# A change to a kernel

A Trainium2 kernel in Tile. Each change is traced through the code before it is run; then its result is given, and at the end why.

## The inputs

From the reference program:

~~~python
D_MODEL = 1024
BATCH = 1
SEQ = 512
DEPTH = 1
EPS = 1e-6
A_HEAD_DIM = 64
A_HEADS_PER_GROUP = 4
A_GROUPS = ((128, 1), (512, 4), (2048, 16))
A_HEADS = A_HEADS_PER_GROUP * len(A_GROUPS)
A_WIDTH = A_HEADS * A_HEAD_DIM
A_OUT = A_HEADS_PER_GROUP * A_HEAD_DIM
A_ROT_DIM = A_HEAD_DIM // 4
A_ROPE_THETA = 500000.0
B_HEADS = 8
B_NOPE = 64
B_ROPE = 32
B_QK = B_NOPE + B_ROPE
B_V = 64
B_Q_RANK = 512
B_KV_RANK = 256
B_ROPE_THETA = 10000.0
B_BLOCK = 128
B_OUT = B_HEADS * B_V
D_FF = 4 * D_MODEL
IN_A = 3 * A_WIDTH
IN_B = B_Q_RANK + B_KV_RANK + B_ROPE
IN_G = 2 * D_MODEL
IN_TOTAL = IN_A + IN_B + IN_G
CHUNK = 64
Q_BLOCK = 128
NEG_BIG = -1e30
EXP_CLIP = 60.0
D_MIX = D_MODEL
N_MIXERS = 4
GROUP_W = D_MIX // N_MIXERS
S5_CH = 16
S5_GROUPS = GROUP_W // S5_CH
S5_STATE = 64
S5_DT_MIN = 1e-3
S5_DT_MAX = 1e-1
HG_HEADS = 4
HG_DH = GROUP_W // HG_HEADS
FOX_HEADS = 4
FOX_DH = GROUP_W // FOX_HEADS
ML_HEADS = 4
ML_DH = GROUP_W // ML_HEADS
ML_CONV = 4
F32 = jnp.float32
def setup_inputs(seed=0):
    out = dict(first_inputs(seed))
    for name, value in second_inputs(seed + 1).items():
        if name != "x":
            out[name + "_2"] = value
    return out
def setup_inputs(seed=0):
    import zlib
    import numpy as np
    out = dict(_drawn_inputs(seed))
    spreads = {}
    factors = {'b_gate': 7.981,
     's5_lambda_re_2': 64.0,
     's5_c_re_2': 2.726,
     'mix_gain_2': 5.301,
     'ln_mix_pre_2': 3.481,
     'ln_mix_post_2': 4.694,
     'ln_ffn_pre_2': 4.369,
     'ln_ffn_post_2': 22.994,
     's5_b_re_2': 2.791,
     's5_b_im_2': 2.947,
     's5_c_im_2': 5.696}
    for name, (base, spread) in spreads.items():
        noise = np.random.default_rng([zlib.crc32(name.encode()), seed]).standard_normal(out[name].shape)
        drawn = base * np.exp(spread * noise) if base else spread * noise
        out[name] = jnp.asarray(drawn.astype(out[name].dtype))
    for name, factor in factors.items():
        out[name] = (out[name] * factor).astype(out[name].dtype)
    return out
~~~

## The kernel

This version passes the check below. Parts that the changes do not touch are left out, as marked.

~~~python
import math
from contextlib import ExitStack, contextmanager
import numpy as np
import concourse.bass as bass
import concourse.tile as tile
from concourse import mybir
from concourse._compat import with_exitstack
F32 = mybir.dt.float32
F32R = mybir.dt.float32r
BF16 = mybir.dt.bfloat16
U32 = mybir.dt.uint32
I32 = mybir.dt.int32
AF = mybir.ActivationFunctionType
OP = mybir.AluOpType
AX = mybir.AxisListType
D = 1024
T = 512
# ... lines 18 to 26 stand in the diff
    u = {}
    qkv = {"q": 0, "k": 768, "v": 1536}
    def rows(k0, n):
        return [128 * (k0 + i) for i in range(n)]
# ... lines 31 to 57 left out
    def grouped(nm, w, sizes):
        for g, n in enumerate(sizes):
            k0 = sum(sizes[:g])
            if g in SEVEN.get(nm, ()):
# ... lines 62 to 65 left out
            elif g + 1 < len(sizes):
# ... lines 67 to 73 left out
    grouped("ff2", "w_ff2", FF1)
    for nm, c0 in (("s5u", 0), ("hq", 256), ("hf", 512), ("fq", 1280), ("fk", 1536), ("mq", 2052), ("mk", 2308)):
        for m in range(2):
            u[nm, m] = ("w_in_2", rows(0, 8), list(range(c0 + 128 * m, c0 + 128 * m + 128)))
    for nm, c0 in (("hi", 768), ("hg", 1024), ("fv", 1792), ("mv", 2564), ("mo", 2820)):
# ... lines 79 to 87 left out
    grouped("down", "w_ffn_down_2", FF2)
    return u
UNITS = _units()
# ... lines 91 to 96 left out
PV = {}
# ... lines 98 to 104 left out
GV = ("norm_mix_post", "norm_mlp_post", "ln_mix_post_2", "ln_ffn_post_2")
# ... lines 106 to 187 left out
def program(ctx: ExitStack, tc: tile.TileContext, A, out):
    nc = tc.nc
    PE, ACT, DVE, POOL = nc.tensor, nc.scalar, nc.vector, nc.gpsimd
# ... lines 191 to 193 left out
    cp = ctx.enter_context(tc.tile_pool(name="cst", bufs=1))
    wpool = ctx.enter_context(tc.tile_pool(name="w", bufs=1))
    gpool = ctx.enter_context(tc.tile_pool(name="glob", bufs=1))
    psum = ctx.enter_context(tc.tile_pool(name="ps", bufs=1, space=bass.MemoryType.PSUM))
    dram = ctx.enter_context(tc.tile_pool(name="scr", bufs=1, space=bass.MemoryType.DRAM))
# ... lines 199 to 201 left out
    def phase(name, **bufs):
        with ExitStack() as st:
            CTX.bufs = bufs
            for a, n in (("cp", "c"), ("sp", "s"), ("up", "u")):
                setattr(CTX, a, st.enter_context(tc.tile_pool(name=f"{n}_{name}", bufs=1, reuse_waits="tile")))
            yield
    def u(nm="u", dt=F32, tag="u"):
        if tag in GLOBAL:
            return gpool.tile([128, 512], dt, name=nm, tag=tag, bufs=GLOBAL[tag])
        return CTX.up.tile([128, 512], dt, name=nm, tag=tag, bufs=CTX.bufs[tag])
    def acc():
        return psum.tile([128, 512], F32, name="acc", tag="acc", bufs=4)
# ... lines 214 to 217 left out
    def small(n, nm="s", bufs=8, p=128):
        return CTX.sp.tile([p, n], F32, name=nm, tag=f"s{nm}", bufs=bufs)
    pv = cp.tile([128, NPV], F32, name="pv")
# ... lines 221 to 223 left out
    cst = cp.tile([128, nr], F32, name="cstt")
# ... lines 225 to 228 left out
    identb = cp.tile([128, 128], BF16, name="identb")
    def pvc(k, i=0, n=1):
        o, _ = PV[k]
        return pv[:, o + i:o + i + n]
    def wload(keys, pieces=1, between=None, eng=DVE):
        tiles = []
        for key in keys:
            _, r, c = UNITS[key]
            n = len(r) * len(c)
            new = lambda nm, dt, bufs: wpool.tile([128, 1024], dt, name=nm, tag=nm, bufs=bufs)[:, 0:n]
            tiles.append((new("wraw", F32, WB[0]), new("whi", F32R, WB[1]), new("wlo", F32R, WB[1]),
                          UOFF[key], n, len(r)))
# ... lines 241 to 257 left out
    def wtile(keys, eng=DVE):
        return ktiles([wload([key], eng=eng)[0] for key in keys])
    def wrows(nm, n, eng=DVE):
        return ktiles([wload([(nm, h)], eng=eng)[0] for h in range(len(TMK[n]))], 0, n)
    def mm3(ps, w, x, first, last):
        PE.matmul(ps, lhsT=w[0], rhs=x[0], start=first, stop=False)
        PE.matmul(ps, lhsT=w[0], rhs=x[1], start=False, stop=False)
        PE.matmul(ps, lhsT=w[1], rhs=x[0], start=False, stop=last)
# ... lines 266 to 278 left out
    def lin(ps, w, xs, ts=ALL, ks=None):
# ... lines 280 to 282 left out
    def lin_fm(xs, keys, eng=DVE):
        ps = acc()
# ... lines 285 to 307 left out
    def layer(ms, keys, xs, sink, first=0, carry=None):
        n = len(xs)
        head, body = ms[:first], ms[first:]
        mm = lambda ps, w, k, ts: lambda: mm3(ps, w[k], (xs[k][0][:, ts], xs[k][1][:, ts]), k == 0, k == n - 1)
        if head:
            before, pre = carry
            A, B = head[:(len(head) + 1) // 2], head[(len(head) + 1) // 2:]
            half = lambda i: (ops if i in spare else acc)()[:, 0:256]
            spare = (3, 4, 8, 9)
            with in_order(mybir.EngineType.PE):
                ps, ws = {}, {}
                def run(ms, h, hooks):
                    for m in ms:
                        if m not in ws:
                            ws[m] = wtile(keys(m))
                        ps[m, h] = half(len(ps))
                    woven([mm(ps[m, h], ws[m], k, HALF[h]) for k in range(n) for m in ms], hooks)
                def sinks(ms, h):
                    for m in ms:
                        sink(m, ps[m, h], HALF[h])
                def rows(h, *ms):
                    if pre.R:
                        pre.spread(h)
                        for a in ms:
                            sinks(a, h)
                hooks = {1 + 4 * b: [f] for b, f in enumerate(pre.turns(before, 1))}
                run(A, 0, {})
                if not pre.R:
                    sinks(A, 0)
                run(B, 0, {7: [lambda: rows(0, A)], **hooks})
                sinks(B, 0)
                run(B, 1, {8: [lambda: rows(1)]})
                if not pre.R:
                    sinks(B, 1)
                run(A, 1, {})
                sinks(head if pre.R else A, 1)
        for m in body:
            sink(m, lin_fm(xs, keys(m)), ALL)
# ... lines 346 to 348 left out
    def output(nm, xs, post, nxt, ahead=None, late=None):
# ... lines 350 to 367 left out
    class Fill:
        def __init__(self, lag=1):
            self.plan, self.later = [], [None] * lag
# ... lines 371 to 389 left out
    class SumSq:
        def __init__(self):
            self.t, self.seen, self.extra = None, set(), {}
        def add(self, src, ts=ALL, eng=None, keep=False):
            if self.t is None:
                self.t = gpool.tile([128, 512], F32, name="ss", tag="ss", bufs=2)
            n = (ts.start, ts.stop)
            if n == (0, T):
                if not self.seen:
                    self.seen = {(h.start, h.stop) for h in HALF}
                    ACT.activation(self.t, src, AF.Square)
                else:
                    for h in HALF:
                        self.add(src[:, h], h, eng)
            elif n not in self.seen:
                self.seen.add(n)
                ACT.activation(self.t[:, ts], src, AF.Square)
            else:
                s = gpool.tile([128, 256], F32, name="sq", tag="sq", bufs=2)
                ACT.activation(s, src, AF.Square)
                if keep:
                    self.extra.setdefault(ts.start, []).append(s)
                else:
                    (eng or DVE).tensor_tensor(self.t[:, ts], self.t[:, ts], s, op=OP.add)
# ... lines 414 to 430 left out
        for _ in steps:
# ... lines 432 to 462 left out
        ps = mps()
# ... lines 464 to 467 left out
    class Post:
        def __init__(self, gk, old, new, tag):
            self.gk, self.old, self.new, self.tag = gk, old, new, tag
            self.ys = [[u("y", tag="h") for _ in range(2)] for _ in range(4)]
            small_ = lambda nm, n: cp.tile([128, n], F32, name=nm, tag=nm, bufs=2)
            self.ms, self.r = small_("mspost", 8), small_("rpost", 4)
            self.pre = None
            self.hs = {}
            self.p = {}
# ... lines 477 to 491 left out
        def seven(self, g, i, j, ps):
            if g == 0 and j == 0:
                if i in (2, 6):
                    t = gpool.tile([128, D], F32, name="hr", tag="hr", bufs=2)
                    ts = [t[:, 0:512], t[:, 512:1024]]
                elif i == 7:
                    ts = [u("p7", tag="g") for _ in range(2)]
                else:
                    r, f = {1: (0, 0), 3: (0, 1), 4: (2, 0), 5: (2, 1)}[i]
                    ts = [self.ys[r + t][f] for t in range(2)]
                self.p[i] = ts
            s = self.p[i][j]
            if g == 0:
                ACT.copy(s, ps)
            else:
                DVE.tensor_tensor(s, ps, s, op=OP.add)
# ... lines 508 to 517 left out
        def sink(self, j, f, ps, part=False):
# ... lines 519 to 524 left out
        def load(self, j):
            self.hs[j] = gpool.tile([128, D], F32, name="hr", tag="hr", bufs=2)
            nc.sync.dma_start(out=self.hs[j], in_=self.old[128 * j:128 * j + 128])
# ... lines 528 to 544 left out
        ACT.activation(junk, src, AF.Square, scale=D ** -0.5, accum_out=dst)
# ... lines 546 to 550 left out
    class Pre:
        def __init__(self, gk):
            self.gk = gk
            self.xs = [(u("xh", F32R, tag="xs"), u("xl", F32R, tag="xs")) for _ in range(KD)]
            self.ms = cp.tile([128, 8], F32, name="mspre", tag="mspre", bufs=2)
            self.r = cp.tile([128, 4], F32, name=f"r_{gk}")
            self.R = None
        def turns(self, post, h):
            def piece(b):
                tp = mps()
# ... lines 561 to 591 left out
        eng.tensor_tensor(X, t1, t2, op=OP.add)
    def tokpick(j):
        return lambda a: a[:, 128 * j:128 * j + 128]
    def mix1(new):
# ... lines 596 to 601 left out
        xs = []
# ... lines 603 to 667 left out
        po = Post("norm_mix_post", A["xt"], new, "u")
# ... lines 669 to 671 left out
    def mixers1(xs, zs, r_tm, rho, RX, rp, maskb):
# ... lines 673 to 690 left out
        def proj_v(g):
            n = 288 if g == 0 else 256
            us = wrows(f"Av{g}", n)
            for j in range(4):
# ... lines 695 to 704 left out
                if g == 0:
# ... lines 706 to 708 left out
                    def turn(kp=kp, j=j):
                        tp = mps()
# ... lines 711 to 715 left out
        def proj_qk(g):
# ... lines 717 to 720 left out
            for j in range(4):
# ... lines 722 to 726 left out
                def turn(j=j, t=t):
                    tp = mps().rearrange("p (a x) -> p a x", a=4)
# ... lines 729 to 750 left out
        def proj_qr():
            us = ktiles([wunit("uqr")], 0, 256)
            for j in range(4):
# ... lines 754 to 759 left out
                tv = t.rearrange("p (h d) -> p h d", h=8)
                for hs in (slice(0, 4), slice(4, 8)):
                    rope(tv[:, hs], rp("ropeB", j, 64), 32, DVE)
                def turn(j=j, t=t):
                    tp = mps()
# ... lines 765 to 798 left out
        class ItemA:
            def __init__(self, g, j0, e):
                self.g, self.j0, self.e = g, j0, e
                self.step = 2 if g else 1
                self.js = range(j0, j0 + self.step)
                self.nb = len(self.blocks(j0))
                self.W = sum(x[1] for x in self.blocks(j0))
# ... lines 806 to 813 left out
            def products(self):
                g, j0, W, step = self.g, self.j0, self.W, self.step
# ... lines 816 to 825 left out
                for jj, j in enumerate(self.js):
                    k0 = self.blocks(j)[0][0]
                    for a in range(2):
                        PE.matmul(Sv[:, jj, a], lhsT=QKV[g]["q"][a][rr, 128 * j:128 * j + 128],
                                  rhs=QKV[g]["k"][a][rr, k0:k0 + W], start=False,
                                  stop=(jj == step - 1 and a == 1))
                        yield
            def scores(self, other):
                for _ in zip(self.products(), other.products()):
# ... lines 835 to 837 left out
            def softmax(self):
                g, j0, e, W, step, Sv = self.g, self.j0, self.e, self.W, self.step, self.Sv
                Pv = self.view(self.P, 1)[:, :, :, 0, 0:W]
                s = stv[g]
                nm = s[:, j0:j0 + step, e:4:2]
# ... lines 843 to 852 left out
            def turn(self):
                tp, self.PT = mps(), u("PT")
                Pv = self.view(self.P, 1)
                tpv, PTv = (self.view(x, self.nb) for x in (tp, self.PT))
                for jj, j in enumerate(self.js):
                    for a in range(2):
                        for b, (c0, w, _) in enumerate(self.blocks(j)):
                            o = c0 - self.blocks(j)[0][0]
                            PE.transpose(tpv[0:w, jj, a, b], Pv[:, jj, a, 0, o:o + w], ident)
                cpy = DVE.tensor_copy if self.e == 0 else ACT.copy
                if self.W == 128 * self.nb:
                    cpy(self.PT, tp)
                else:
                    for b, (c0, w, _) in enumerate(self.blocks(self.j0)):
                        cpy(PTv[0:w, 0, :, b], tpv[0:w, 0, :, b])
            def out(self):
# ... lines 869 to 871 left out
                po = pos[g, jp].rearrange("p (j h d) -> p j h d", j=2, h=4)
                PTv = self.view(self.PT, self.nb)
                for jj, j in enumerate(self.js):
                    for a in range(2):
                        h = 2 * a + e
                        for b, (c0, w, v) in enumerate(self.blocks(j)):
                            PE.matmul(po[:, j % 2, h], lhsT=PTv[0:w, jj, a, b],
                                      rhs=QKV[g]["v"][v][0:w, 64 * h:64 * h + 64], start=(b == 0),
                                      stop=(b == self.nb - 1))
                if e and self.js[-1] % 2:
                    (ACT.copy if jp else DVE.tensor_copy)(OG[g, jp], pos[g, jp])
        def weights_a():
# ... lines 884 to 894 left out
            for g in range(3):
                DVE.tensor_tensor(w[:, :, g], M, sv[:, :, g, 0:4], op=OP.subtract)
# ... lines 897 to 903 left out
            for (g, jp), o in OG.items():
                x = 4 * (g > 0) + 2 * jp
                ov = o.rearrange("p (j h d) -> p j h d", j=2, h=4)
                POOL.tensor_tensor(ov, ov, w[:, x:x + 2, g, :, None].to_broadcast([128, 2, 4, 64]), op=OP.mult)
# ... lines 908 to 918 left out
        zero = CTX.cp.tile([128, 1], BF16, name="zero")
        POOL.memset(zero, 0.0)
        class ItemB:
            def __init__(self, p, i, e):
                self.p, self.i, self.e = p, i, e
# ... lines 924 to 938 left out
            def turn(self):
                tp, self.PT = mps(), u("PT")
                for kt in range(4):
                    PE.transpose(tp[:, 128 * kt:128 * kt + 128], self.P[:, 128 * kt:128 * kt + 128], ident)
                (ACT.copy if self.e else DVE.tensor_copy)(self.PT, tp)
            def out(self):
# ... lines 945 to 951 left out
                po = pos["b", p]
                for kt in range(4):
                    for f, PT in enumerate((last_pt[0], self.PT)):
                        h = 2 * p + f
                        PE.matmul(po[64 * f:64 * f + 64, 128 * i:128 * i + 128],
                                  lhsT=VB[kt][:, 64 * h:64 * h + 64], rhs=PT[:, 128 * kt:128 * kt + 128],
                                  start=False, stop=(i == 3 and kt == 3))
                if i == 3:
                    OB.append(split(po, nm="ob", tag="h"))
        hb = CTX.cp.tile([128, 16], F32, name="hb")
        DVE.tensor_scalar(hb, pvc("b_gate", 0, 16), 0.5, None, op0=OP.mult)
        gates = {}
        def gate(m, tag):
# ... lines 965 to 970 left out
            ACT.activation(gt, gt, AF.Tanh, scale=0.5, bias=hb[:, m:m + 1])
# ... lines 972 to 1019 left out
    class Pairs:
        def __init__(self, nm, sizes):
            self.a, self.n, self.first, self.ops, m = {}, {}, {}, {}, 0
            self.mark = None
            self.of = {}
            for g, n in enumerate(sizes):
                if g in SEVEN[nm]:
                    self.of.update({m + i: (g, i // 2) for i in range(n)})
                m += n
        def add(self, m, a, ts):
            if m not in self.of:
                return False
            p = self.of[m]
            self.a.setdefault(p, {})[m] = a
            self.n[p] = self.n.get(p, 0) + ts.stop - ts.start
            if self.n[p] == 2 * T:
                a = self.a.pop(p)
                self.pair(p, *(a[m] for m in sorted(a)))
# ... lines 1038 to 1044 stand in the diff
            POOL.tensor_tensor(y[:, t1], b[:, t0], x[:, t1], op=OP.subtract)
            if p[1] == 0:
                self.first[p[0]] = u("a0h", F32R, tag="g"), u("a0l", F32R, tag="g")
            a0 = tuple(t[:, HALF[p[1]]] for t in self.first[p[0]])
            ACT.copy(a0[0], a[:, t0])
            DVE.tensor_tensor(a0[1], a[:, t0], a0[0].bitcast(F32), op=OP.subtract)
            bs, xs, ys = (split(t, tag="g", nm="pr") for t in (b, x, y))
            half = lambda s, t: tuple(v[:, t] for v in s)
# ... lines 1053 to 1059 stand in the diff
            o = UOFF[(nm, g), r, f]
            with tc.issue_after(pairs.mark):
                nc.sync.dma_start(out=W[r, f], in_=A["wp"][o:o + 128 * 1024].rearrange("(p n) -> p n", p=128))
        A0, B0, B1, t = W[0, 0], W[1, 0], W[1, 1], W[0, 1]
        def parts(raw):
            hi, lo = (wpool.tile([128, 1024], F32R, name=n, tag=n, bufs=WB[1]) for n in ("whi", "wlo"))
            ACT.copy(hi, raw)
            DVE.tensor_tensor(lo, raw, hi.bitcast(F32), op=OP.subtract)
            return [(hi[:, 512 * i:512 * i + 512], lo[:, 512 * i:512 * i + 512]) for i in range(2)]
# ... lines 1069 to 1080 stand in the diff
        for i, w in weights():
            for j in range(2):
                ps = ops() if i == 7 else acc()
                for k in range(2):
                    xh, xl = pairs.ops[g, k][i]
# ... lines 1086 to 1107 stand in the diff
                continue
            hs = [hid[m] for m in ms]
            if g + 1 < len(sizes):
                for f in range(2):
                    ws = ktiles([wload([((nm, g), f, i)])[0] for i in range(n // 2)], 0, 512)
                    for j in range(4):
                        ps = acc()
                        woven(by_token(ps, hs, ws, j, range(n), n), {})
                        post.part(g, j, f, ps)
            else:
                post.gains()
                wk = [wload([((nm, g), k)])[0] for k in range(n)]
                ws = [ktiles(wk, 512 * f, 512) for f in range(2)]
                with in_order(mybir.EngineType.PE):
                    for j in range(4):
                        pss = acc(), acc()
                        steps = [by_token(pss[f], hs, ws[f], j, range(n), n) for f in range(2)]
                        if nxt is None and j == 3:
                            woven(steps[0], {})
                            post.sink(j, 0, pss[0], True)
                            woven(steps[1], {})
                            post.sink(j, 1, pss[1], True)
                        else:
                            turn = {3 + b: [t] for b, t in enumerate(nxt.turns(post, 0))} if j == 3 else {}
                            woven([st for pair in zip(*steps) for st in pair], turn)
                            for f in range(2):
                                post.sink(j, f, pss[f], True)
                        post.done(j, nxt)
            n0 += n
# ... lines 1137 to 1147 stand in the diff
            ACT.activation(hi, a, AF.Square)
            POOL.tensor_tensor(a, a, a, op=OP.mult)
            DVE.tensor_tensor(lo, a, hi.bitcast(F32), op=OP.subtract)
        def stats():
            DVE.tensor_scalar(r2, both(pre.ms, slice(0, 4)), EPS, None, op0=OP.add)
            DVE.reciprocal(r2, r2)
            po.scaled(r2)
# ... lines 1155 to 1164 stand in the diff
        eng.tensor_tensor(t[1], ai, bi, op=OP.mult)
        eng.tensor_tensor(re, t[0], t[1], op=OP.subtract)
        eng.tensor_tensor(t[0], ar, bi, op=OP.mult)
# ... lines 1168 to 1173 stand in the diff
            nc.scalar.dma_start(out=p2, in_=A["p2"][:, 0:n5])
            def pc(k):
                o, n = P2OFF[k]
                return p2[:, o:o + n]
            sc = CTX.cp.tile([128, 32, 8], F32, name="s5s")
            ix = iter(range(32))
            self.nx = nx = lambda: sc[:, next(ix), :]
            lr, dt, mag, ang, w0, w1 = (nx() for _ in range(6))
# ... lines 1182 to 1192 left out
            for q, dst in ((0.25, uph[0]), (0.0, uph[1])):
                DVE.tensor_scalar(w0, ang, 1.0 / (2 * math.pi), q, op0=OP.mult, op1=OP.add)
                DVE.tensor_scalar(w0, w0, MAGIC, None, op0=OP.add)
                DVE.tensor_scalar(w0, w0, MAGIC, None, op0=OP.subtract)
# ... lines 1197 to 1202 left out
            self.pw = pw = [None] + [(nx(), nx()) for _ in range(4)]
# ... lines 1204 to 1224 left out
            DVE.tensor_tensor(w0, w0, w1, op=OP.subtract)
            DVE.tensor_tensor(cf[1], w0, den, op=OP.mult)
            self.b3 = lambda a, hb=None: (a if hb is None else a[:, 4 * hb:4 * hb + 4])[:, :, None].to_broadcast(
                [128, 8 if hb is None else 4, 16])
            v3 = lambda a: a.rearrange("p (b q) -> p b q", q=16)
            tmp = u("s5t", tag="s5")
            self.tq = [v3(tmp[:, 64 * i:64 * i + 64]) for i in range(4)]
            tb = u("s5b", tag="s5")
# ... lines 1233 to 1236 left out
            self.VM, self.CP = [[None] * 2, [None] * 2], [[None] * 2, [None] * 2]
            self.TM, self.RH = [None] * 2, [None] * 2
            self.CT = [[None] * 2, [None] * 2]
        def maps(self, hb):
# ... lines 1241 to 1247 stand in the diff
            def pad(dst, i, src, neg=False):
                d = dst.rearrange("p (b i e q) -> p b i e q", b=4, i=4, e=2)
                for e in range(2):
                    r = slice(64 * e, 64 * e + 64)
                    POOL.tensor_scalar(d[r, :, i, e, :], src[r], -1.0 if neg else 1.0, 0.0, op0=OP.mult, op1=OP.add)
            bb = [b[:, h4] for b in self.bb]
            cc = [c[:, h4] for c in self.cc]
            for i in range(4):
                if i == 3:
                    re, im = bb
                else:
                    re, im = tq[2:4]
                    cmul(re, im, b3(pw[3 - i][0], hb), b3(pw[3 - i][1], hb), *bb, tq[0:2])
# ... lines 1261 to 1264 left out
            for i in range(4):
                re, im = tq[2:4]
                cmul(re, im, b3(pw[i + 1][0], hb), b3(pw[i + 1][1], hb), *cc, tq[0:2])
# ... lines 1268 to 1281 stand in the diff
                o = kp_[0:32, 128 * b:128 * b + 128]
                for c in range(2):
                    PE.matmul(o[:, 0:32], lhsT=bl[c], rhs=C0[:, 128 * b + 32 * c:128 * b + 32 * c + 32],
                              start=(c == 0), stop=(c == 1))
                for c in range(2):
                    PE.matmul(o[:, 32:128], lhsT=bl[c], rhs=CP[c][:, 128 * b:128 * b + 96],
                              start=(c == 0), stop=(c == 1))
            ks = u("ks", tag="s5")
            kv = ks[0:32].rearrange("p (b x) -> p b x", b=4)
            DVE.tensor_copy(ks[0:32], kp_[0:32])
            dd = CTX.sp.tile([32, 128], F32, name="s5d", tag="s5d", bufs=1).rearrange("p (b x) -> p b x", b=4)
            od, _ = P2OFF["d"]
# ... lines 1294 to 1315 stand in the diff
                n = 1 << s_
                for hb in range(2):
                    src = [f(self.CT[c][hb])[:, :, 0:n] for c in range(2)]
                    dst = [f(self.CT[c][hb])[:, :, n:2 * n] for c in range(2)]
                    pb = [cur[c][:, 4 * hb:4 * hb + 4, None].to_broadcast([128, 4, n]) for c in range(2)]
                    cmul(*dst, *src, *pb, [f(t)[:, :, 0:n] for t in ts])
# ... lines 1322 to 1327 stand in the diff
        nc.gpsimd.dma_start(out=p2, in_=A["p2"][:, o2:ow])
        nc.gpsimd.dma_start(out=wglu, in_=A["p2"][:, ow:ow + 512])
        causal = CTX.cp.tile([128, 128], BF16, name="causal")
# ... lines 1331 to 1334 left out
        for n in (64, 128, 256):
            again[n] = CTX.cp.tile([128, T], F32, name=f"again{n}")
            POOL.memset(again[n], 1.0)
            POOL.memset(again[n][:, 0:T:n], 0.0)
# ... lines 1339 to 1341 left out
        pre = carry[1]
        pre.rows()
        xs, rt, RX = pre.xs, pre.r, pre.R
        first = {}
        def first_sink(key, ps, ts):
            if key not in first:
                first[key] = u(key[0])
            o, r = first[key][:, ts], RX[:, ts]
            if key[0] == "s5u":
                i4 = lambda a: a.rearrange("p (c i) -> p i c", i=4)
                c = slice(ts.start // 4, ts.stop // 4)
                o, ps, r = first[key].rearrange("p (i c) -> p i c", i=4)[:, :, c], i4(ps), i4(r)
            DVE.tensor_tensor(o, ps, r, op=OP.mult)
        layer([(nm, m) for nm in ("s5u", "hf", "hq") for m in range(2)], lambda key: [key], xs, first_sink,
              first=HEAD, carry=carry)
        rh = CTX.cp.tile([128, 4], F32, name="rh2")
        DVE.tensor_scalar(rh, rt, 0.5, None, op0=OP.mult)
        with in_order(mybir.EngineType.PE):
            Y, NC, ahead = mixers2(xs, rt, rh, RX, first, s5, p2, pc, wglu, causal, hm, again)
        po, nxt = Post("ln_mix_post_2", old, new, "u"), Pre("ln_ffn_pre_2")
        output("out2", Y, po, nxt, ahead, lambda: NC.end(1))
        return po, nxt
    def mixers2(xs, rt, rh, RX, first, s5, p2, pc, wglu, causal, hm, again):
        def fm(nm, m, sink, eng=DVE):
            w, ps = wtile([(nm, m)], eng), acc()
# ... lines 1367 to 1369 left out
            sink(m, ps)
            yield
        def tm(nm, sink, n=256, eng=DVE):
            us = wrows(nm, n, eng)
            for j in range(4):
                ps = acc()
                lin_tm(ps[:, 0:n], xs, tokpick(j), us, 0, n)
                sink(j, ps)
# ... lines 1378 to 1384 left out
        def two(nm, tag="u"):
# ... lines 1386 to 1393 left out
        for mt in range(2):
            UB.append(u("ub", tag="h"))
            sd = dram.tile([128, 512], F32, name="sd", tag="sd", bufs=2)
# ... lines 1397 to 1399 left out
        def s5_in(hb):
            v = []
            for c in range(2):
                ps = ops()
                for b in range(4):
                    PE.matmul(ps[:, 128 * b:128 * b + 128], lhsT=s5.VM[c][hb][:, 128 * b:128 * b + 128],
                              rhs=UB[hb][:, 128 * b:128 * b + 128], start=True, stop=True)
                v.append(ps)
            C, S = s5.CT[0][hb], s5.CT[1][hb]
            t = [u("s5w", tag="h") for _ in range(4)]
# ... lines 1410 to 1413 left out
            POOL.tensor_tensor(t[0], t[0], t[1], op=OP.add)
            POOL.tensor_tensor(t[2], t[2], t[3], op=OP.subtract)
            DVE.tensor_tensor_scan(t[1], s5.RH[hb], t[0], 0.0, op0=OP.mult, op1=OP.add)
            DVE.tensor_tensor_scan(t[3], s5.RH[hb], t[2], 0.0, op0=OP.mult, op1=OP.add)
# ... lines 1418 to 1421 left out
            X = [u("s5x") for _ in range(2)]
            for x in X:
                POOL.memset(f4(x)[:, :, 0:1], 0.0)
            POOL.tensor_tensor(f4(X[0])[:, :, 1:128], f4(t[0])[:, :, 0:127], f4(t[2])[:, :, 0:127], op=OP.subtract)
            POOL.tensor_tensor(f4(X[1])[:, :, 1:128], f4(t[1])[:, :, 0:127], f4(t[3])[:, :, 0:127], op=OP.add)
            return X
        gf = []
        def s5_out(hb, X):
            ps = ops()
            for b in range(4):
                c_ = slice(128 * b, 128 * b + 128)
                PE.matmul(ps[:, c_], lhsT=s5.TM[hb][:, c_], rhs=UB[hb][:, c_], start=True, stop=False)
                PE.matmul(ps[:, c_], lhsT=s5.CP[0][hb][:, c_], rhs=X[0][:, c_], start=False, stop=False)
                PE.matmul(ps[:, c_], lhsT=s5.CP[1][hb][:, c_], rhs=X[1][:, c_], start=False, stop=True)
            g = u("gfi", tag="h")
            ACT.activation(g, ps, AF.Gelu_apprx_tanh)
            sd = dram.tile([128, 512], F32, name="sg", tag="sg", bufs=2)
# ... lines 1439 to 1441 left out
            nc.sync.dma_start(out=gf[hb], in_=sd)
# ... lines 1443 to 1458 left out
        def s5_end(r):
            RA = spread(r)
            hg_ = CTX.cp.tile([128, 2], F32, name="hgain")
            DVE.tensor_scalar(hg_, pvc("mix_gain_2", 0, 2), 0.5, None, op0=OP.mult)
            YA = []
            for m in range(2):
# ... lines 1465 to 1469 left out
                DVE.scalar_tensor_tensor(v(lo), y, g, v(hi).bitcast(F32), op0=OP.mult, op1=OP.subtract)
                YA.append((hi, lo))
            return YA
        def lower_bounds():
            lbt = CTX.cp.tile([128, 6], F32, name="lbt")
            lg = pvc("hgrn_lb_logits_2", 0, 2)
            DVE.tensor_tensor(lbt[:, 0:2], lg, lg, op=OP.subtract)
# ... lines 1477 to 1479 left out
            DVE.tensor_tensor(lbt[:, 2:4], lbt[:, 0:2], lbt[:, 0:2], op=OP.subtract)
# ... lines 1481 to 1485 left out
        def decay(m):
# ... lines 1487 to 1494 left out
            POOL.tensor_tensor(w, w, l1, op=OP.subtract)
# ... lines 1496 to 1501 left out
        def hscan(m, seg):
            b = u("hb")
            DVE.tensor_tensor_scan(b, again[seg], hf[m], 0.0, op0=OP.mult, op1=OP.add)
            return b
        def coarse(m):
# ... lines 1507 to 1509 left out
            for L in (256, 128, 64):
# ... lines 1511 to 1517 left out
                POOL.tensor_tensor(e4[:, :, 0], b4[:, :, 0], end[:, :, None].to_broadcast([128, n, L]),
                                   op=OP.subtract)
# ... lines 1520 to 1524 left out
        G = CTX.cp.tile([128, 4, 12], F32, name="G")
        _, HV = two("hv", "g")
# ... lines 1527 to 1529 left out
        LS2 = CTX.cp.tile([128, 4, 12], F32, name="LS2")
        CB = CTX.cp.tile([128, 4, 8], F32, name="CB")
        EM = CTX.cp.tile([128, 4, 4], F32, name="EM")
        def gates_log():
            LS = CTX.cp.tile([128, 4, 12], F32, name="LS")
# ... lines 1535 to 1537 left out
            return DVE.scalar_tensor_tensor(LS2, G, 0.0, LS, op0=OP.min, op1=OP.subtract)
# ... lines 1539 to 1580 left out
        def conv(half, lst):
            def sink(m, ps):
# ... lines 1583 to 1606 left out
        def fox_sink(nm):
            r1, r2, sg, sc = {"fq": (64, 96, 1.0, 0.125), "fk": (96, 64, -1.0, 1.0)}[nm]
            def sink(m, ps):
# ... lines 1610 to 1721 left out
        class Headnorm:
            def __init__(self, O, mul, extra, gi, nm):
                self.O, self.mul, self.extra, self.gi = O, mul, extra, gi
                self.res = [(u(nm + "h", F32R), u(nm + "l", F32R)) for _ in range(2)]
            def part(self, i):
                O = self.O[i]
# ... lines 1728 to 1740 left out
            def end(self, i):
                tp = mps()
# ... lines 1743 to 1775 left out
        def d_out(h, ST, po):
            for j in range(4):
                c0 = 130 * (j % 2) + 65 * (h % 2)
                for i in range(j + 1):
                    PE.matmul(po[j // 2][:, c0:c0 + 65], lhsT=ST[h, i][:, 128 * (j - i):128 * (j - i) + 128],
                              rhs=MV[i][:, h, :], start=(i == 0), stop=(i == j))
        def d_end(m, po, MO):
            for jb in range(2):
                pv_ = po[jb][:, 0:260].rearrange("p (j h d) -> p j h d", j=2, h=2)
# ... lines 1785 to 1803 left out
        def c_turn(i, h, P, PT):
            n = 128 * i + 128
            tp = mps()
            for kt in range(i + 1):
                PE.transpose(tp[:, 128 * kt:128 * kt + 128], P[i, h][:, 128 * kt:128 * kt + 128], ident)
            PT[i, h] = u("PT", tag="g")
            (ACT.copy if h % 2 else DVE.tensor_copy)(PT[i, h][:, 0:n], tp[:, 0:n])
        def c_out(i, h, PT, po):
            if h == 0:
                po[i] = ops()
            for kt in range(i + 1):
                PE.matmul(po[i][:, 64 * h:64 * h + 64], lhsT=PT[i, h][:, 128 * kt:128 * kt + 128],
                          rhs=FV[kt][:, 64 * h:64 * h + 64], start=(kt == 0), stop=(kt == i))
        def c_end(i, po, fl, FOj):
            DVE.reciprocal(fl[i], fl[i])
            DVE.tensor_tensor(FOj[i].rearrange("p (h d) -> p h d", h=4),
                              po[i][:, 0:256].rearrange("p (h d) -> p h d", h=4),
                              fl[i][:, :, None].to_broadcast([128, 4, 64]), op=OP.mult)
        plan.extend([tm("hi", hi_sink, 268), tm("mv", mv_sink), tm("fv", fv_sink)])
        plan.append(tm("hg", hg_sink))
        plan.extend([fm("mq", m, conv(0, mq)) for m in range(2)] + [fm("mk", m, conv(1, mk)) for m in range(2)])
        plan.extend([fm("fq", m, fox_sink("fq")) for m in range(2)] + [fm("fk", m, fox_sink("fk")) for m in range(2)])
        plan.append(tm("mo", mo_sink))
# ... lines 1827 to 1861 left out
        po = [ops(), ops()]
        reg = lambda j, h: po[j // 2][:, 256 * (j % 2) + 64 * h:256 * (j % 2) + 64 * h + 64]
# ... lines 1864 to 1884 left out
        HO, _ = two("ho", "h")
        for i in range(2):
# ... lines 1887 to 1893 left out
            (ACT.copy if i else DVE.tensor_copy)(HO[i], po[i])
        NB = Headnorm(HO, lambda o, i: DVE.tensor_tensor(o, o, SGt[i], op=OP.mult), rh, 2, "yb")
        YA = s5_end(r)
        fill(1)
        MO, _ = two("mo")
        ST, dpo = {}, {}
        half = CTX.cp.tile([128, 4], F32, name="half")
        POOL.memset(half, 0.5)
# ... lines 1902 to 1965 left out
    def ffn2(carry, old, new):
        pre = carry[1]
        pre.rows()
        R = pre.R
        hid, sil = {}, {}
        def sink(key, ps, ts):
            nm, m = key
# ... lines 1973 to 1981 left out
            if pairs.add(m, sil[m], ts):
                return
            if m not in hid:
                hid[m] = u("hidh", F32R, tag="g"), u("hidl", F32R, tag="g")
            hi, lo = (t[:, ts] for t in hid[m])
            ACT.copy(hi, a)
            DVE.tensor_tensor(lo, a, hi.bitcast(F32), op=OP.subtract)
        po, pairs = Post("ln_ffn_post_2", old, new, "u"), Pairs("down", FF2)
        groups(FF2, lambda m: [("gate", m), ("up", m)], pre.xs, sink, carry, "down", hid, po, None,
               [lambda: po.scaled(pre.r)], pairs)
    hd = [dram.tile([T, D], F32, name=f"hd{i}") for i in range(3)]
# ... lines 1993 to 2003 stand in the diff
    from concourse.bass_utils import run_bass_kernel_spmd
    arrays = pack(inputs)
    nc = bacc.Bacc("TRN2", target_bir_lowering=False, num_devices=1)
# ... lines 2007 to 2014 left out
~~~

## The check

Each version is built for the chip and then run in the instruction-level simulator with its race detector on. The run must end, and the outputs must be finite and agree with the reference within bounds. A version can fail by a data race, a semaphore race, a deadlock, NaN or inf, wrong values, a read of memory that it has not written, or a refusal by the build. The simulator fills memory that was never written with NaN and refuses most reads of bytes that still belong to an earlier tile. Tile gives a tile its slot at its first write; tiles of one tag take their slots in the order in which the code first writes them, while other ready work may be reordered; a deadlock over slots is found when the kernel is built. The race detector takes semaphore waits and drains, with what follows from them, as order. Queue order serves between TensorE's matmuls and transposes, except in the row-tile case below; on another engine it does not order a compute instruction's write after an earlier compute instruction's read, whatever the distance. It also counts as data races, when nothing orders them, two engines on one PSUM bank and 32-partition quadrant, reads included; two matmuls from different row tiles of one tiling mode into one bank and quadrant; and two Pool instructions in which different Q7 cores both read or both write the same 16 partitions, the cores being counted from each operand's start partition. A wait on an engine's compute instruction covers its earlier compute instructions. Most reads of SBUF or PSUM bytes last written under another tensor's name are refused, padding included.

## Change 1, to the kernel above

~~~diff
--- before.py
+++ after.py
@@ -18,9 +18,9 @@
 KD = D // 128
 EPS = 1e-6
 NEG = -1e30
-FF1 = (6, 6, 6, 6, 4, 4)
+FF1 = (4,) * 8
 FF2 = (4, 4, 4, 4, 2, 4)
-SEVEN = {"down": range(4)}
+SEVEN = {"ff2": range(7), "down": range(4)}
 TMK = {256: ((0, 4), (4, 4)), 268: ((0, 3), (3, 3), (6, 2)), 288: ((0, 3), (3, 3), (6, 2)),
        384: ((0, 2), (2, 2)), 512: ((0, 2),)}
 def _units():
@@ -1038,7 +1038,7 @@
             return True
         def pair(self, p, a, b):
             t0, t1 = HALF
-            x, y = u("sx"), u("sy")
+            x, y = u("sx", tag="sx"), u("sy", tag="sx")
             POOL.tensor_tensor(x[:, t0], a[:, t1], b[:, t1], op=OP.add)
             POOL.tensor_tensor(x[:, t1], x[:, t0], a[:, t0], op=OP.subtract)
             POOL.tensor_tensor(y[:, t0], a[:, t0], a[:, t1], op=OP.subtract)
@@ -1053,7 +1053,7 @@
             self.ops[p] = {1: a0, 2: half(bs, t0), 4: half(bs, t1), 5: half(xs, t0), 6: half(xs, t1),
                            7: half(ys, t0), 3: half(ys, t1)}
             self.mark = self.mark or last(mybir.EngineType.Activation)
-    def seven(nm, g, pairs, post):
+    def seven(nm, g, pairs, post, eng):
         W = {}
         for r, f in ((0, 0), (1, 0), (1, 1), (0, 1)):
             W[r, f] = CTX.up.tile([128, 1024], F32, name="wq", tag="wq", bufs=4)
@@ -1069,12 +1069,12 @@
         def weights():
             yield 1, parts(A0)
             yield 2, parts(B0)
-            POOL.tensor_tensor(t, B1, t, op=OP.subtract)
+            eng.tensor_tensor(t, B1, t, op=OP.subtract)
             yield 7, parts(t)
-            POOL.tensor_tensor(t, t, A0, op=OP.add)
+            eng.tensor_tensor(t, t, A0, op=OP.add)
             yield 6, parts(t)
-            POOL.tensor_tensor(B0, B0, t, op=OP.subtract)
-            POOL.tensor_tensor(t, B1, t, op=OP.subtract)
+            eng.tensor_tensor(B0, B0, t, op=OP.subtract)
+            eng.tensor_tensor(t, B1, t, op=OP.subtract)
             yield 4, parts(B0)
             yield 5, parts(t)
             yield 3, parts(B1)
@@ -1086,22 +1086,23 @@
                     c = slice(128 * j, 128 * j + 128)
                     mm3(ps, (xh[:, c], xl[:, c]), w[k], k == 0, k == 1)
                 post.seven(g, i, j, ps)
-    def groups(sizes, tiles, xs, sink, carry, nm, hid, post, nxt, between=(), pairs=None):
+    def groups(sizes, tiles, xs, sink, carry, nm, hid, post, nxt, between=(), pairs=None,
+               eng=POOL):
         n0 = 0
         lead = 0
         for g, n in enumerate(sizes):
             ms = list(range(n0, n0 + n))
             todo = [x for m in ms[lead:] for x in tiles(m)]
+            lead = 1 if g + 1 < len(sizes) else 0
+            todo += [x for m in range(n0 + n, n0 + n + lead) for x in tiles(m)]
             layer(todo, lambda key: [key], xs, sink, first=0 if g else HEAD, carry=carry)
-            lead = 1 if g + 1 < len(sizes) else 0
-            layer([x for m in range(n0 + n, n0 + n + lead) for x in tiles(m)], lambda key: [key], xs, sink)
             if g < len(between):
                 with ExitStack() as st:
                     for e in (mybir.EngineType.Pool, mybir.EngineType.DVE, mybir.EngineType.Activation):
                         st.enter_context(tc.issue_after(last(e)))
                     between[g]()
             if g in SEVEN.get(nm, ()):
-                seven(nm, g, pairs, post)
+                seven(nm, g, pairs, post, eng)
                 if g + 1 not in SEVEN[nm]:
                     post.joined()
                 n0 += n
@@ -1137,11 +1138,19 @@
     def ffn1(carry, old, new, s5):
         r2 = cp.tile([128, 4], F32, name="r2f")
         pre = carry[1]
-        hid = {}
+        hid, rel = {}, {}
         def sink(key, ps, ts):
             m = key[1]
+            if m in pairs.of:
+                if m not in rel:
+                    rel[m] = u("relu")
+                a = rel[m][:, ts]
+                ACT.activation(a, ps, AF.Relu)
+                ACT.activation(a, a, AF.Square)
+                pairs.add(m, rel[m], ts)
+                return
             if m not in hid:
-                hid[m] = u("hidh", F32R, tag="hid"), u("hidl", F32R, tag="hid")
+                hid[m] = u("hidh", F32R, tag="g"), u("hidl", F32R, tag="g")
             hi, lo = (t[:, ts] for t in hid[m])
             a = u("relu")[:, ts]
             ACT.activation(a, ps, AF.Relu)
@@ -1155,10 +1164,11 @@
             s5.scalars()
         maps = [s5.maps(hb) for hb in range(2)]
         step = lambda *ms: lambda: [next(m, None) for m in ms]
-        po = Post("norm_mlp_post", old, new, "hid")
+        po, pairs = Post("norm_mlp_post", old, new, "u"), Pairs("ff2", FF1)
         nxt = Pre("ln_mix_pre_2")
         groups(FF1, lambda m: [("ff1", m)], pre.xs, sink, carry, "ff2", hid, po, nxt,
-               [lambda: (stats(), step(maps[0])()), step(*maps), step(maps[1]), s5.tables])
+               [stats, step(maps[0]), step(maps[0]), step(maps[1]), step(maps[1]), s5.tables, lambda: None, s5.load],
+               pairs, DVE)
         return po, nxt
     def cmul(re, im, ar, ai, br, bi, t, eng=POOL):
         eng.tensor_tensor(t[0], ar, br, op=OP.mult)
@@ -1168,6 +1178,27 @@
         eng.tensor_tensor(t[1], ai, br, op=OP.mult)
         eng.tensor_tensor(im, t[0], t[1], op=OP.add)
     class S5:
+        def __init__(self):
+            self.kept = {}
+        def keep(self, nm, c, hb, t):
+            d = self.kept[nm, c, hb] = dram.tile([128, 512], F32, name=f"k{nm}{c}{hb}")
+            nc.sync.dma_start(out=d, in_=t)
+        def load(self):
+            for hb in range(2):
+                for nm, to in (("vm", self.VM), ("ct", self.CT), ("rh", self.RH)):
+                    for c in range(2 if nm != "rh" else 1):
+                        self.back(nm, c, hb, to)
+            for hb in range(2):
+                for nm, to in (("tm", self.TM), ("cp", self.CP)):
+                    for c in range(2 if nm != "tm" else 1):
+                        self.back(nm, c, hb, to)
+        def back(self, nm, c, hb, to):
+            t = u(nm, tag="g")
+            nc.sync.dma_start(out=t, in_=self.kept[nm, c, hb])
+            if nm in ("rh", "tm"):
+                to[hb] = t
+            else:
+                to[c][hb] = t
         def scalars(self):
             n5 = P2OFF["gb"][0]
             self.p2 = p2 = CTX.cp.tile([128, n5], F32, name="p2")
@@ -1241,7 +1272,7 @@
             pw, tq, b3 = self.pw, self.tq, self.b3
             h4 = slice(4 * hb, 4 * hb + 4)
             VP = [u("vp", tag="s5") for _ in range(2)]
-            CP = [u("cp", tag="g") for _ in range(2)]
+            CP = [u("cp", tag="s5") for _ in range(2)]
             C0 = u("c0", tag="s5")
             for t in VP + CP + [C0]:
                 POOL.memset(t, 0.0)
@@ -1268,14 +1299,15 @@
                 pad(CP[0], i, re)
                 pad(CP[1], i, im, neg=True)
             for c in range(2):
-                self.CP[c][hb] = CP[c]
+                self.keep("cp", c, hb, CP[c])
             yield
             for c in range(2):
                 tp = mps()
                 for b in range(4):
                     PE.transpose(tp[:, 128 * b:128 * b + 128], VP[c][:, 128 * b:128 * b + 128], ident)
-                self.VM[c][hb] = u("vm", tag="g")
-                (ACT.copy if c else DVE.tensor_copy)(self.VM[c][hb], tp)
+                vm = u("vm", tag="s5")
+                (ACT.copy if c else DVE.tensor_copy)(vm, tp)
+                self.keep("vm", c, hb, vm)
             kp_ = mps()
             for b in range(4):
                 bl = [VP[c][:, 128 * b + 96:128 * b + 128] for c in range(2)]
@@ -1294,22 +1326,24 @@
             DVE.tensor_tensor(dd, ident[0:32, None, 0:32].to_broadcast([32, 4, 32]),
                               self.p2[0:32, od + 4 * hb:od + 4 * hb + 4, None].to_broadcast([32, 4, 32]), op=OP.mult)
             DVE.tensor_tensor(kv[:, :, 0:32], kv[:, :, 0:32], dd, op=OP.add)
-            self.TM[hb] = u("tmx", tag="g")
-            POOL.memset(self.TM[hb], 0.0)
-            tv = self.TM[hb].rearrange("p (b x) -> p b x", b=4)
+            tm = u("tmx", tag="s5")
+            POOL.memset(tm, 0.0)
+            tv = tm.rearrange("p (b x) -> p b x", b=4)
             for i in range(4):
                 (ACT.copy if i % 2 else DVE.tensor_copy)(tv[32 * i:32 * i + 32, :, 32 * i:128],
                                                          kv[:, :, 0:128 - 32 * i])
+            self.keep("tm", 0, hb, tm)
         def tables(self):
             f = lambda t: t.rearrange("p (b c) -> p b c", b=4)
             cur = self.ph[1]
             for hb in range(2):
-                self.RH[hb] = u("rh", tag="g")
+                self.RH[hb] = u("rh", tag="s5")
                 for c in range(2):
-                    self.CT[c][hb] = u("ct", tag="g")
+                    self.CT[c][hb] = u("ct", tag="s5")
                     POOL.memset(f(self.CT[c][hb])[:, :, 0:1], 1.0 - c)
                 DVE.tensor_copy(f(self.RH[hb]), self.rho4[:, 4 * hb:4 * hb + 4, None].to_broadcast([128, 4, 128]))
                 POOL.memset(f(self.RH[hb])[:, :, 0:1], 0.0)
+                self.keep("rh", 0, hb, self.RH[hb])
             other = (self.nx(), self.nx())
             ts = [u("s5u", tag="s5") for _ in range(2)]
             for s_ in range(7):
@@ -1322,6 +1356,9 @@
                 if s_ < 6:
                     cmul(*other, *cur, *cur, self.scr2, DVE)
                     cur, other = other, cur
+            for hb in range(2):
+                for c in range(2):
+                    self.keep("ct", c, hb, self.CT[c][hb])
     def mix2(carry, old, new, s5):
         o2, ow = P2OFF["gb"][0], P2OFF["wglu"][0]
         p2, wglu = CTX.cp.tile([128, ow - o2], F32, name="p2b"), u("wglu")
@@ -1993,11 +2030,11 @@
     with phase("m1", u=11, z=12):
         carry = mix1(hd[0])
     s5 = S5()
-    with phase("f1", u=3, hid=14, s5=6):
+    with phase("f1", u=5, sx=2, s5=9):
         carry = ffn1(carry, hd[0], hd[1], s5)
     with phase("m2", u=20):
         carry = mix2(carry, hd[1], hd[2], s5)
-    with phase("f2", u=8):
+    with phase("f2", u=6, sx=2):
         ffn2(carry, hd[2], out)
 def kernel(**inputs):
     import concourse.bacc as bacc
~~~

### Trace

1. The hunks, in order.
 - FF1 becomes eight groups of 4, and SEVEN gains "ff2": range(7).
 - pair(): x and y move to tag sx.
 - seven() takes eng for its four weight sums.
 - groups(): the lead keys join todo, leaving one layer() call.
 - ffn1 sink: paired m keep rel[m] (tag u), other m use hid in tag g.
 - ffn1 call: Post tag "u", Pairs, eight between entries, DVE.
 - S5: kept, keep, load and back with DRAM tiles. CP, VM, TM, RH and CT are built in tag s5 and reloaded into tag g.
 - Phases: f1 u=5, sx=2, s5=9; f2 u=6, sx=2.

2. Coverage. Eight groups of 4 are 32 tiles of 128, or 4096 = D_FF rows; the old (6,6,6,6,4,4) is also 32. `self.of.update({m + i: (g, i // 2) ...})` gives m=0,1 to (0,0), m=2,3 to (0,1), and m=26,27 to (6,1). m=28..31 stay out of `of`. seven() loops k over 2 and ops[g, k], so n=4 is what it needs. Group 7 takes the else branch with n=4, as the old last group did. The SEVEN branch of grouped() is left out; it already serves "down" groups of 4 and is reached with the same arguments.

3. layer with merged todo. Group 0 of ffn1: ms=0..3 plus lead m=4, five keys. HEAD is not printed, but `spare = (3, 4, 8, 9)` matches ten halves, a head of five. A=0,1,2 and B=3,4: half indices 0-2, 3-4, 5-6, 7-9. Would a shorter todo have broken the head? Merging keeps it at five. Groups 1..6 have three remaining keys plus one lead; group 7 has m=29,30,31. In ffn2 group 0 has ten keys in the same order as before, and the head slice has the same leading keys. Code order is unchanged there.

4. Pair completion. n[p] grows by 256 per half and fires at 2*T = 1024. With R unset in ffn1 (no pre.rows()), sinks go A half 0, B half 0, B half 1, A half 1. Could (0,1) fire before (0,0), leaving first[0] missing? m=3 finishes in B half 1, but m=2 only in A half 1, after 0 and 1. So (0,0) fires at m=1, (0,1) at m=2. For later groups the order is plain.

5. Slots of tag u in f1. rel[0..4] are all live before A half 1: five tiles, five slots. (0,0) then reads 0 and 1 and frees them, (0,1) frees 2 and 3, and rel[4] stays as lead. Steady state: lead rel[4g], then 4g+1, pair, 4g+2, 4g+3, pair, next lead: at most about three. Hook scratch in B half 0 comes before rel[3]'s first write, so a transient tile is free to end. Are x and y a cycle with sx=2? Both are read only in the pair itself, and their splits go to g. Closed. The inner lines of turns() and Post.sink are left out.

6. Slots of tag g. Per group: first 2, plus splits of b, x, y for two pairs, 12; total 14. p7 adds 2, and hid[28] at group 6 adds 2: 18. ffn2 at its group 3 has the same 14 + 2 + 2 with hid[16], so that count was already served. The S5 tiles no longer sit in g during groups 1..6. Group 7: hid[28..31] is 8, then load() asks for 16. hid's first writes all precede between[7], so none queues behind a load. If 18 slots exist, ten loads fit (vm, ct, rh of both hb: 5+5) and six wait for hid, which the last matmuls release. Those matmuls need weights and hr tiles in other tags, and ready work may be reordered past an unslotted DMA. issue_after puts edges only on Pool, DVE and ACT instructions, not on these SP DMAs. No cycle in the printed lines.

7. Slots of tag s5. s5t and s5b are 2; maps part one adds VP 2, CP 2, C0 1: 7. Part two: vm0 and vm1 reach 9; ks waits for vm0's store, which depends on nothing later. The kp_ matmuls then free VP, CP and C0; tmx follows. maps[1] starts only after two steps of maps[0]. tables(): RH 2, CT 4, s5u 2 = 8, with s5t and s5b ended. Fits in 9. Each generator formerly received two next() calls and still does.

8. keep names are distinct (kcp00 ... kct11), and hd0..hd2 live together in the same bufs=1 pool. Is every byte written before keep? CP is memset whole. vm is copied from four 128-column transposes. tm is memset. RH is written by a full copy. CT column 0 is memset and doubling with n=1..64 fills 128. The ct keeps come after the loop. load() follows all of them in code, and the DRAM tile's write-then-read is a tracked dependency; the Trainium skill's DMA page asks for a completion wait there, which the tracking emits. back() rebinds RH, TM, VM, CP and CT entries, and mixers2 reads them through s5, so it gets the g tiles. CP is read by kp_ through the local list, still live.

9. Values. `ACT.activation(a, ps, AF.Relu)` and then Square in place yields relu squared in fp32, split later inside pair(). The 1/rms-squared factor is common per token and goes through po.scaled(r2), as in ffn2 with pre.r. post.p starts at g==0, and joined() fires at g=6 since 7 is not in range(7). No middle part() group exists now; ys comes from joined, and sink(..., True) adds to it. hr holds p[2] and p[6] until joined, before gains() at group 7. joined's body is left out but already serves ffn2.

10. Engines and space. DVE sums take fp32 SBUF tiles starting at partition 0 and touch no PSUM. f1: tiles were 23 x 2 KiB = 46 KiB; now 16 x 2 = 32 plus wq 4 x 4 = 16, which is 48 KiB. Growth is 2 KiB; the phase total cannot be formed. f2 stays at 8 tiles.

11. Weighing. No printed line fails. The riskiest new access is load() into g while hid is live; it is closed by hid's earlier first writes and by kept tiles that are fully written. What remains open is the hidden use of u and g in turns/done, and 2 KiB of space. The forecast is a pass.

Verdict before the run: it passes the check (chance of passing: 74 in 100).

### Result

The version passed the check. It also gave the right result on a Trainium2 chip.

## Why change 1 passed

A near version deadlocked:

~~~text
DeadlockException: Deadlock detected!
Tile wraw_4988 (needed by I-4991, InstDMACopy from kernel.py::244) is waiting for a slot of tag 'wraw' (without tag= or offset=, a tile's tag is its name) of pool 'w' (bufs=3); all of that tag's slots are held by wraw_4844, wraw_4900, wraw_4934.
Tile sy_4561 (needed by I-4564, InstTensorTensor from kernel.py::1044) is waiting for a slot of tag 'u' of pool 'u_f1' (bufs=6); all of that tag's slots are held by relu_4306, relu_4309, relu_4312, relu_4421, relu_4424, sx_4560.
[cut]
~~~

From that version to this one:

~~~diff
--- before.py
+++ after.py
@@ -1039,5 +1039,5 @@
         def pair(self, p, a, b):
             t0, t1 = HALF
-            x, y = u("sx"), u("sy")
+            x, y = u("sx", tag="sx"), u("sy", tag="sx")
             POOL.tensor_tensor(x[:, t0], a[:, t1], b[:, t1], op=OP.add)
             POOL.tensor_tensor(x[:, t1], x[:, t0], a[:, t0], op=OP.subtract)
@@ -2031,9 +2031,9 @@
         carry = mix1(hd[0])
     s5 = S5()
-    with phase("f1", u=6, s5=10, wq=4):
+    with phase("f1", u=5, sx=2, s5=9):
         carry = ffn1(carry, hd[0], hd[1], s5)
     with phase("m2", u=20):
         carry = mix2(carry, hd[1], hd[2], s5)
-    with phase("f2", u=8):
+    with phase("f2", u=6, sx=2):
         ffn2(carry, hd[2], out)
 def kernel(**inputs):
~~~

The tightest place is the head of `ffn1`. Its five keys give five `rel[m]` tiles, and `sinks(A, 0)`, `sinks(B, 0)` and `sinks(B, 1)` all precede the last half of m=0, 1 and 2. When m=1 completes pair (0, 0), all five are live: 0 and 1 are being read, 2 and 3 wait for the next pair, 4 for group 1. `pair` then needs x and y together, because y's second half reads `x[:, t1]` and its first half reads `a`. The demand is seven slots.

This version supplies them as `u=5, sx=2`, through `x, y = u("sx", tag="sx"), u("sy", tag="sx")`. The near version drew all seven from `u=6`. Its message shows this: five `relu` tiles and `sx_4560` hold tag `u`, and `sy_4561` waits. None of the five can be released before y is written or later code runs. The `wraw` wait is likely a consequence of the stalled pair. The deciding rule, that a tile takes its slot at first write and that slot deadlocks are found while building, comes from the task's check and the message. The near version therefore gave no program for a chip.

The trace in hindsight. The forecast was right, and step 5 decided it: "five tiles, five slots", with x and y apart in `sx=2`. It did not say that a shared tag would need seven. Its "at most about three" is loose: from group 1 on, two are demanded at once.

Step 7 is false at "ks waits for vm0's store": the kp_ matmuls, which precede the copy into ks, end the reads of VP and C0, three slots (CP's two also wait for their own stores), so no wait on vm0's store is forced. The peak of 9 stands.

Steps 5, 6 and 9 rested partly on left-out lines: scratch in the hooks, the size of tag g and the body of `joined`. The pass settles those and the 2 KiB of growth in step 10.

To carry over. When a change keeps tiles alive across a split head of a layer, count the tiles live at the first consumer plus the scratch that consumer must hold together, and compare the sum with the slots of each tag they share.
